# A change to a kernel

A Trainium2 kernel in raw Bass. Each change is traced through the code before it is run; then its result is given, and at the end why.

## The inputs

From the reference program:

~~~python
D_MODEL = 1024
BATCH = 1
SEQ = 1024
DEPTH = 1
DEC_BATCH = 8
DEC_SEQ = 1
PAST_LEN = 4096
PAGE_SIZE = 128
D_MIX = D_MODEL
NSA_WIDTH = D_MIX // 2
SSM_WIDTH = D_MIX - NSA_WIDTH
HEAD_DIM = 64
N_HEADS = NSA_WIDTH // HEAD_DIM
N_KV = 2
GQA = N_HEADS // N_KV
KV_WIDTH = N_KV * HEAD_DIM
N_BRANCH = 3
CMP_BLOCK = 32
SEL_BLOCK = 64
CMP_PER_SEL = SEL_BLOCK // CMP_BLOCK
N_SEL = 16
WINDOW = 512
WIN_QBLOCK = 128
SEL_QCHUNK = 32
SSM_GROUP = 16
N_SSM_GROUPS = SSM_WIDTH // SSM_GROUP
SSM_STATE = 64
N_BUCKETS = 32
MAX_DISTANCE = 128
N_MEM = 256
MEM_HEADS = 4
MEM_HEAD_DIM = 128
MEM_WIDTH = MEM_HEADS * MEM_HEAD_DIM
D_FF = -(-(8 * D_MODEL) // (3 * 256)) * 256
EPS = 1e-6
NEG = -1e30
TINY = 1e-30
FORCE = 1e4
SCALE = HEAD_DIM ** -0.5
MEM_SCALE = MEM_HEAD_DIM ** -0.5
OFF_KVC = NSA_WIDTH
OFF_KVS = OFF_KVC + 2 * KV_WIDTH
OFF_KVW = OFF_KVS + 2 * KV_WIDTH
OFF_GATE = OFF_KVW + 2 * KV_WIDTH
OFF_U = OFF_GATE + N_HEADS * N_BRANCH
IN_COLS = OFF_U + SSM_WIDTH
~~~

The reference program's inputs, by name, type and shape:

~~~text
x_prompt: float32 [1, 1024, 1024]
x_sample: float32 [8, 1, 1024]
cache_kv_cmp: float32 [1, 320, 128, 2, 2, 64]
cache_kv_sel: float32 [1, 320, 128, 2, 2, 64]
cache_kv_win: float32 [1, 8, 512, 2, 2, 64]
state_ssm_re: float32 [1, 8, 32, 64]
state_ssm_im: float32 [1, 8, 32, 64]
cache_mem_kv: float32 [1, 8, 256, 2, 4, 128]
page_table: int32 [8, 32]
mem_prompt: float32 [1, 256, 1024]
w_in: float32 [1, 1024, 1816]
w_out: float32 [1, 1024, 1024]
norm_g: float32 [1, 6, 1024]
grp_norm_g: float32 [1, 1024]
cmp_pos: float32 [1, 2, 32, 64]
cmp_proj: float32 [1, 2, 64, 64]
rel_bias: float32 [32, 8]
ssm_a_re: float32 [1, 32, 64]
ssm_a_im: float32 [1, 32, 64]
ssm_b_re: float32 [1, 32, 64, 16]
ssm_b_im: float32 [1, 32, 64, 16]
ssm_c_re: float32 [1, 32, 16, 64]
ssm_c_im: float32 [1, 32, 16, 64]
ssm_d: float32 [1, 512]
ssm_log_dt: float32 [1, 32]
glu_w: float32 [1, 512, 512]
glu_b: float32 [1, 512]
mem_norm_g: float32 [1, 1024]
xq: float32 [1, 1024, 512]
xkv: float32 [1, 1024, 1024]
xo: float32 [1, 512, 1024]
ffn_wi: float32 [1, 1024, 5632]
ffn_wo: float32 [1, 2816, 1024]
~~~

## The kernel

This version passes the check below. Parts that the changes do not touch are left out, as marked.

~~~python
from contextlib import ExitStack
from math import log, pi
import numpy as np
import concourse.bass as bass
from concourse import mybir
F32 = mybir.dt.float32
F32R = mybir.dt.float32r
I32 = mybir.dt.int32
U32 = mybir.dt.uint32
ALU = mybir.AluOpType
ACT = mybir.ActivationFunctionType
X = mybir.AxisListType.X
# ... lines 13 to 15 left out
T = 1024
NT = T // P
DB = 8
TC = T + DB
CH = TC // 3
HD = 64
NH = 8
# ... lines 23 to 41 left out
NPAIR = 16
L4 = 4
NC = T // L4
# ... lines 45 to 57 left out
QS = 4
AHEAD = 2
NPM = AHEAD + 1
VL = T + P - 1
def bucket_ranges():
    n = np.arange(T)
    big = 16 + (np.log(np.maximum(n, 16).astype(np.float32) / 16) / log(8) * 16).astype(np.int32)
    b = np.where(n < 16, n, np.minimum(big, 31))
    return [(int(v), int(np.argmax(b == v)), int(T - 1 - np.argmax(b[::-1] == v))) for v in np.unique(b)]
def token_tile(i):
    return (i * P, P) if i < NT else (T, DB)
def attention_units():
    out = []
    for i in range(NT):
        out.append((i, 0, 0, 0, 4 * (i + 1)))
        for h in range(NH):
            out.append((i, h, 1, 0, P * (i + 1)))
            k0 = max(0, i - 4) * P
            out.append((i, h, 2, k0, P * (i + 1) - k0))
    return out
SUMS_AT = 2
LINE_AT = {SUMS_AT + 3 * n: n for n in range(4 * DB)}
BETWEEN = {a + 1: [("sT", n)] for a, n in LINE_AT.items()}
BETWEEN.update({SUMS_AT + 3 * 4 * DB + 1 + 2 * b: [("sP", b)] for b in range(DB)})
BETWEEN.update({122: ["sc"], 124: ["sps", "scT"], 127: ["sov", "ix1"], 130: ["ix2"]})
def ffn_items():
    items = []
    for grp in range(NGRP):
        for k in group_tiles(grp):
            items += [("g", k), ("u", k)]
        items += [("o", grp, m) for m in range(0, 8, 2)]
    return items
def group_tiles(grp):
    return range(grp * FG, min(NF, (grp + 1) * FG))
TAIL = [("glu", 0), ("gT", 0), ("gT", 1), ("gT", 2)] + [("n0", i) for i in range(4)]
TAIL += [("glu", 1), ("gT", 3)] + [("n0", i) for i in range(4, NT)]
TAIL += [("wT", b) for b in range(DB)] + [("gT", 4), "wS", ("gT", 5), ("glu", 2), "wP", ("gT", 6), "wO", ("gT", 7), ("glu", 3)]
TAIL += [("gT", n) for n in range(8, 2 * DB)]
KV_AT = {4: 1, 8: 2, 13: 3, 18: 5, 22: 6, 26: 7}
# ... lines 97 to 102 stand in the diff
    order = []
    for i in range(NT + 1 + LAG):
        if i <= NT:
            order.append((f"b{n}", i))
        if i == 1:
            order.append(("rs", n))
        if i >= LAG:
            order.append((f"f{n}", i - LAG))
    return order
def psum_plan():
    order = ["par"] + [("n1", i) for i in range(NT + 1)] + ["C", "h0"]
    order += [("in", m, c) for m in range(4, 6) for c in range(2)]
    order += [("mn", i) for i in range(2)]
    order += [("in", m, c) for m in range(6, 8) for c in range(2)]
    order += [("mk", c) for c in range(8)]
    order += [("SA", 0)]
    for j in range(NPAIR):
        order += ([("SA", j + 1)] if j + 1 < NPAIR else []) + [("SB", j)]
    for i in range(NT + 1):
        order += [("kv", i)] + ([("kT", i - 1)] if i else [])
    order += ["cproj"]
    order += [("in", m, c) for m in range(4) for c in range(2)]
    for j in range(NPAIR):
        order += [("V", j)] + ([("bt", j - 8)] if j >= 8 else [])
    order += ["ys", "st"] + [("sst", q) for q in range(4)]
    n = len(attention_units())
    for a in range(n + AHEAD + 1):
        if a < n:
            order.append(("SC", a))
        if AHEAD <= a < n + AHEAD:
            order.append(("TR", a - AHEAD))
        if a > AHEAD:
            order.append(("PV", a - AHEAD - 1))
        order += BETWEEN.get(a, [])
    for key in TAIL:
        order += [key + (0,), key + (1,)] if key[0] == "glu" else [key]
    order += ["gS"] + [("ss", c) for c in range(2)] + ["gP", "gO", "oT0", "oT1"]
    order += [("n0", NT)]
    order += [("wo", m, c) for m in range(8) for c in range(2)]
# ... lines 142 to 158 left out
def hymba_step(nc, x_prompt, x_sample, cache_kv_cmp, cache_kv_sel, cache_kv_win, state_ssm_re, state_ssm_im,
# ... lines 160 to 167 left out
    with ctx:
        def sb(name, shape, dt=F32):
            return ctx.enter_context(nc.sbuf_tensor(name, shape, dt))
        def sem(name):
            return ctx.enter_context(nc.semaphore(name))
        ident = sb("ident", [P, P])
# ... lines 174 to 204 left out
        A = sb("A", [P, 49504])
        def at(first, *shape):
            n = int(np.prod(shape))
            v = A[:, first:first + n]
            if len(shape) == 2:
                v = v.rearrange("p (a b) -> p a b", b=shape[1])
            elif len(shape) == 3:
                v = v.rearrange("p (a b c) -> p a b c", b=shape[1], c=shape[2])
            elif len(shape) == 4:
                v = v.rearrange("p (a b c d) -> p a b c d", b=shape[1], c=shape[2], d=shape[3])
            return v
        def exact(name, first, *shape, dt=F32R):
            v = nc.alloc_sbuf_tensor_at(name, [P, int(np.prod(shape))], dt, offset=arena_at + 4 * first)[:, :]
            if len(shape) == 2:
                v = v.rearrange("p (a b) -> p a b", b=shape[1])
            return v
        qT = at(26720, 4, TC)
        vkeep = at(8224, NT, 2 * P)
        kTd = exact("kTd", 14368, 2 * NKV, T, dt=F32)
        kH = exact("kH", 33056, 2 * NKV, T)
        kL = exact("kL", 14368, 2 * NKV, T)
        qS = exact("qS", 43296, QS, P)
        U2 = at(10272, NPAIR, NC)
        summ = at(0, DB, 2 * P)
        kcTs = at(2048, DB, P)
        vcs = at(3072, DB, P)
        hT = at(18464, KD, TC)
        wkv = at(26720, KD, KVC + NG)
        gring = [at(30848, ROWS * 256), at(4128, ROWS * 256), at(6176, ROWS * 256)]
        NS = 4
        wring = at(33056, NS, KD, P)
        xin = at(0, NT + 1, D)
        junk = at(10272, D)
        uTm = at(29792, 2, TC)
        kvst = at(47488, 2, KVC + NG)
        posP = at(43872, 256)
        cprod = at(44128, 2, 256)
        prow = at(44896, P)
        drow = at(45024, P)
        dtrow = at(49376, P)
        kvS = kvst[:, NT % 2, 0:KVC]
        H = at(0, NC + 1, 2, NPAIR)
        CP = at(37152, 2, NPAIR, 5, 32)
# ... lines 248 to 253 stand in the diff
        cc = at(26720 + 1024, 2, NPAIR, 16)
        q = at(26720 + 1536, 4, NPAIR, 16)
        craw = at(26720 + 2560, 8, HD)
        h0row = at(14368, 2, 2048)
        V8 = at(46000, VL)
        prm = at(47200, 16, NPAIR)
        st_rows = at(49280, P)
        sst_rows = at(0, 4 * D)
        r1 = at(44896, 16, 2, 2 * NPAIR)
        turn = A[:, 46400:46400 + 17 * 64].rearrange("p (n a b j) -> p n a b j", n=17, a=2, b=2)
        apw = at(44896 + 1024, 15, 2, NPAIR)
        us3 = at(42656, NPAIR, DB)
        h0T = at(42784, 2, NPAIR, DB)
        hs = at(43040, 2, NPAIR, DB)
        yF = at(44896, 4, TC)
        SQ = at(44896, 4, TC)
        RS = at(41280, TC)
        oF = at(0, 4, TC)
        junkR = at(26720, D)
        dtmp = at(26720 + D, 2, D)
        scr = at(42400, 512)
        junk2 = at(29792, D)
        BT = at(18464, NH, T)
        far = at(37152, NH, P)
        Pm = at(38176, NPM, T)
        PT = at(41248, 2, T)
        hank = at(30848, 2, T)
        qz = sb("qz", [P, DB, 64])
        oN = at(10272, NT, NH * HD)
        oNT = exact("oNT", 10240, NT * 4, P, dt=F32).rearrange("p (i k) t -> p i k t", k=4)
        oST = qz[:, 0:4, 0:DB]
        wK = at(26720, DB, 4, P)
        wV = at(14368, DB, 4, P)
        kTw = at(26720, DB, 512)
        Pw = at(9192, 512)
        PTw = at(9704, 4, 64)
        Pc = at(0, P)
        PcT = at(128, 64)
        score = at(192, 64)
# ... lines 293 to 351 left out
        def slot(key):
            s = U[key] % 4
            return PS[:, 2 * s:2 * s + 2, :].rearrange("p a b -> p (a b)")
# ... lines 355 to 358 left out
        win_row = nc.dram_tensor("new_window_row", [DB, 256], F32, kind="Internal").ap()
        q_row = nc.dram_tensor("sample_memory_queries", [DB, XH * P], F32, kind="Internal").ap()
        sel_row = nc.dram_tensor("new_selected_row", [DB, 256], F32, kind="Internal").ap()
        filled = sem("filled")
        emptied = [sem(f"emptied{s}") for s in range(4)]
        w_loaded = [sem(f"w_loaded{s}") for s in range(NS)]
        consts = sem("consts")
        params = sem("params")
        x_in = [sem(f"x_in{s}") for s in range(NT + 1)]
        wkv_in = sem("wkv_in")
        pos_in = sem("pos_in")
        pblk_zero = sem("pblk_zero")
        tab_in = sem("tab_in")
        s5_arg = sem("s5_arg")
        s5_fun = sem("s5_fun")
        win_stored = sem("win_stored")
        states_staged = sem("states_staged")
        res_stat2 = sem("res_stat2")
        res_inv = sem("res_inv")
        y_sq = sem("y_sq")
        y_sum = sem("y_sum")
        mem_stat = sem("mem_stat")
        on_stat = sem("on_stat")
        oF_ready = sem("oF_ready")
        mkv_out = sem("mkv_out")
        mkv_in = sem("mkv_in")
        weighted = sem("weighted")
        b_in = sem("b_in")
        c_in = sem("c_in")
        xn_ready = sem("xn_ready")
        rt_ready = sem("rt_ready")
        kv_stored = [sem(f"kv_stored{s}") for s in range(2)]
        kv_ready = sem("kv_ready")
        prod_ready = sem("prod_ready")
        rows_saved = sem("rows_saved")
        gat = [sem(f"gat{s}") for s in range(3)]
        posB_in = sem("posB_in")
        summ_ready = sem("summ_ready")
        pline_ready = sem("pline_ready")
        pt_in = sem("pt_in")
# ... lines 399 to 404 stand in the diff
        pc_ready = sem("pc_ready")
        phys_ready = sem("phys_ready")
        line_ready = sem("line_ready")
        v8_out = sem("v8_out")
        V64_in = sem("V64_in")
        hank_in = [sem(f"hank_in{s}") for s in range(2)]
        far_ready = sem("far_ready")
        k_hi = sem("k_hi")
        k_lo = sem("k_lo")
        q_hi = sem("q_hi")
        q_lo = sem("q_lo")
        c_raw = sem("c_raw")
        dve_gate = sem("dve_gate")
        exp_ready = sem("exp_ready")
        nbuf_in = sem("nbuf_in")
        vs_ready = sem("vs_ready")
        pw_raw = sem("pw_raw")
        pw_exp = sem("pw_exp")
        pw_ready = sem("pw_ready")
        oS_ready = sem("oS_ready")
        y_ready = sem("y_ready")
        gelu_ready = sem("gelu_ready")
        sq_ready = sem("sq_ready")
        m_ready = sem("m_ready")
        on_ready = sem("on_ready")
        x1_in = sem("x1_in")
        grow_in = sem("grow_in")
        res_stat = sem("res_stat")
        res_sum = sem("res_sum")
        res_norm = sem("res_norm")
        mem_in = sem("mem_in")
        mem_norm = sem("mem_norm")
        vm_in = sem("vm_in")
        kst_in = [sem(f"kst_in{s}") for s in range(DB)]
        qrow_ready = sem("qrow_ready")
        qrow_out = sem("qrow_out")
        qB_in = sem("qB_in")
        kq_ready = sem("kq_ready")
        kq_summed = sem("kq_summed")
        sx_raw = sem("sx_raw")
# ... lines 445 to 463 left out
        dve_own = sem("dve_own")
        act_own = sem("act_own")
        pool_own = sem("pool_own")
        def full(eng, key):
            eng.wait_ge(filled, U[key] + 1)
        def read_out(eng, key):
            eng.wait_ge(emptied[U[key] % 4], U[key] // 4 + 1)
        def free(ins, key):
            ins.then_inc(emptied[U[key] % 4], 1)
        class Own:
            def __init__(self, eng, s):
                self.eng, self.sem, self.n = eng, s, 0
            def step(self, ins):
                ins.then_inc(self.sem, 1)
                self.n += 1
            def settle(self):
                self.eng.wait_ge(self.sem, self.n)
            def then(self, ins):
                self.step(ins)
                self.settle()
# ... lines 484 to 529 left out
        def _(sp):
# ... lines 531 to 534 left out
            def state_parameters():
                with nc.allow_non_contiguous_dma(reason="rows of 16 numbers"):
                    for part, src in enumerate((ssm_b_re, ssm_b_im)):
                        sp.dma_start(braw[:, part], src[0].rearrange("(j a) p i -> (a p) j i", a=2)).then_inc(b_in, 16)
                for part, src in enumerate((ssm_c_re, ssm_c_im)):
                    sp.dma_start(craw[:, 4 * part:4 * part + 4],
                                 src[0].rearrange("(q g) i p -> (g i) q p", g=8)).then_inc(c_in, 16)
                for part, src in enumerate((state_ssm_re, state_ssm_im)):
                    sp.dma_start(h0row[0:DB, part], src[0].rearrange("b g p -> b (g p)")).then_inc(c_in, 16)
# ... lines 544 to 556 left out
            for it, (src, kt, _) in enumerate(stream):
# ... lines 558 to 575 left out
                elif it == first_glu:
                    sp.wait_ge(rows_saved, 64)
# ... lines 578 to 596 left out
        def _(pe):
# ... lines 598 to 602 left out
            def mm(out, lhsT, rhs, start=True, stop=True):
                return nc.tensor.matmul(out, lhsT=lhsT, rhs=rhs, start=start, stop=stop, skip_group_check=True)
            def tr(out, in_):
                b, n = in_.base_partition(), in_.shape[0]
                return nc.tensor.transpose(out, in_, ident[b:b + n, b:b + n])
            def add_tr(out, in_, start, stop):
                return nc.tensor.matmul(out, lhsT=in_, rhs=ident[:, :], is_transpose=True, start=start, stop=stop,
# ... lines 610 to 615 left out
            def dense(stage, tiles, kts, rhs):
                for m in tiles:
# ... lines 618 to 622 left out
                    for n, kt in enumerate(kts):
                        w = next_weights()
                        for kk in range(kt):
                            r = rhs(k)
                            for c in range(3):
                                ins = mm(outs[c], w[:, kk], r[:, c * CH:(c + 1) * CH], k == 0, k == last)
# ... lines 629 to 631 left out
            def exact_products(outs, wh, wl, xh, xl, first, last):
                for n, (w, x) in enumerate(((wl, xh), (wh, xl), (wh, xh))):
                    for c in range(3):
                        ins = mm(outs[c], w, x[:, c * CH:(c + 1) * CH], first and n == 0, last and n == 2)
# ... lines 636 to 650 left out
            def kv_transposes(i):
# ... lines 652 to 655 left out
                for c in range(2):
                    ins = mm(s[:, 256 + 4 * c:260 + 4 * c], cprod[:, i % 2, c * P:(c + 1) * P], block_of[:, :])
# ... lines 658 to 666 left out
            for part in range(2):
                for j in range(NPAIR):
                    c = (part * NPAIR + j) * DB
                    ins = tr(s[:, c:c + DB], h0row[0:DB, part, j * P:(j + 1) * P])
# ... lines 671 to 683 left out
            for c in range(8):
                w = next_weights()
                s = open_(("mk", c))
                for i in range(2):
                    for k in range(KD):
                        ins = mm(s[:, i * P:(i + 1) * P], memT[:, k, i * P:(i + 1) * P], w[:, k], k == 0, k == KD - 1)
                ins.then_inc(filled, 1)
            def s5_matrices(j):
                s = open_(("SA", j))
                for part in range(2):
                    tr(s[:, part * P:(part + 1) * P], WT[:, part, j])
                for l in range(L4):
                    for part in range(2):
                        ins = mm(s[32 * l:32 * l + 32, 512 + 32 * l:640], WT[:, part, j, 96:P],
                                 CP[:, part, j, 0:L4 - l].rearrange("p k c -> p (k c)"), part == 0, part == 1)
                ins.then_inc(filled, 1)
            pe.wait_ge(s5_built, 1)
            pe.wait_ge(u_moved, 1)
            s5_matrices(0)
            for j in range(NPAIR):
                if j + 1 < NPAIR:
                    s5_matrices(j + 1)
                read_out(pe, ("SA", j))
                s = open_(("SB", j))
                for part in range(2):
                    mm(s[:, part * NC:(part + 1) * NC], Wm[j % 2][:, part], U2[:, j])
                for part in range(2):
                    mm(s[:, 512 + part * DB:512 + (part + 1) * DB], Wm[j % 2][96:P, part], us3[96:P, j])
                mm(s[:, 528:528 + NC], Tm[j % 2], U2[:, j]).then_inc(filled, 1)
            pe.wait_ge(wkv_in, 16)
            for i in range(NT + 1):
                c0, n = token_tile(i)
                s = open_(("kv", i))
                for k in range(KD):
                    mm(s[0:n, 0:512], hT[:, k, c0:c0 + n], wkv[:, k, 0:512], k == 0, k == KD - 1)
                    ins = mm(s[0:n, 512:KVC + NG], hT[:, k, c0:c0 + n], wkv[:, k, 512:KVC + NG], k == 0, k == KD - 1)
                ins.then_inc(filled, 1)
                if i:
                    kv_transposes(i - 1)
            read_out(pe, ("kT", NT - 1))
            s = open_("cproj")
            mm(s[:, 0:32], pblk[:, 0], csum[:, 0])
            mm(s[0:32, 32:32 + P], csum[:, 1], pblk[:, 1]).then_inc(filled, 1)
# ... lines 727 to 736 stand in the diff
                    pe.wait_ge(hank_in[h % 2], 16 * (h // 2 + 1))
                    s = open_(("bt", h))
                    for c in range(2):
                        ins = mm(s[:, c * 512:(c + 1) * 512], flip[:, :], hank[:, h % 2, c * 512:(c + 1) * 512])
                    ins.then_inc(filled, 1)
            pe.wait_ge(hs_ready, 1)
            s = open_("ys")
            for j in range(NPAIR):
                q, m = j % 4, j // 4
                for part in range(2):
                    ins = mm(s[32 * q:32 * q + 32, m * DB:(m + 1) * DB], CP[:, part, j, 0], hs[:, part, j],
                             part == 0, part == 1)
            ins.then_inc(filled, 1)
            s = open_("st")
            tr(s[0:32, 0:P], H[:, NC].rearrange("p a j -> p (a j)")).then_inc(filled, 1)
            for q in range(4):
                s = open_(("sst", q))
                for n in range(8):
                    r = q * 8 + n
                    ins = tr(s[0:DB, n * P:(n + 1) * P], hs[:, r // NPAIR, r % NPAIR])
                ins.then_inc(filled, 1)
            def compressed_branch(key):
                if key[0] == "sT":
                    n = key[1]
                    pe.wait_ge(weighted, n + 1)
                    s = open_(key)
                    for c in range(2):
                        for r in range(ROWS):
                            ins = add_tr(s[:, c * P:(c + 1) * P], gring[n % 3][:, r * 256 + c * P:r * 256 + (c + 1) * P],
                                         r == 0, r == ROWS - 1)
                    ins.then_inc(filled, 1)
                elif key[0] == "sP":
                    b = key[1]
                    pe.wait_ge(summ_ready, b + 1)
                    s = open_(key)
                    mm(s[:, 0:P], pblk[:, 0], summ[:, b, 0:P])
                    mm(s[:, P:2 * P], summ[:, b, P:2 * P], pblk[:, 1]).then_inc(filled, 1)
                elif key == "sc":
                    read_out(pe, ("sP", DB - 1))
# ... lines 776 to 778 left out
                    for b in range(DB):
                        ins = mm(s[0:64, 0:P], qz[:, b], kcTs[:, b], b == 0, b == DB - 1)
                    ins.then_inc(filled, 1)
                elif key == "sps":
                    pe.wait_ge(pc_ready, 1)
                    s = open_(key)
                    mm(s[0:64, 0:P], same[:, :], Pc[0:64]).then_inc(filled, 1)
# ... lines 786 to 788 left out
                elif key == "sov":
                    read_out(pe, "scT")
                    s = open_(key)
                    for b in range(DB):
                        ins = mm(s[:, b * 8:b * 8 + 8], vcs[:, b], PcT[:, b * 8:b * 8 + 8])
# ... lines 794 to 798 left out
                elif key == "ix2":
                    read_out(pe, "ix1")
                    s = open_(key)
                    mm(s[0:SL, 0:64], spread[:, :], p15[0:SLOTS]).then_inc(filled, 1)
            n_at = len(AT)
            for a in range(n_at + AHEAD + 1):
                if a < n_at:
# ... lines 806 to 808 left out
                    if br == 0:
                        for h in range(NH):
                            lo, c = 64 * (h % 2), 512 * (h % 2) + h // 2 * CB
                            ins = mm(s[:, c:c + nk], qT[lo:lo + 64, h // 2, i * P:(i + 1) * P],
                                     kcT[lo:lo + 64, h // GQ, 0:nk])
                    else:
# ... lines 815 to 820 left out
                        for c in range(0, nk, 512):
                            w = min(512, nk - c)
                            mm(s[:, c:c + w], qS[:, u % QS], kL[:, n, k0 + c:k0 + c + w], True, False)
                            ins = mm(s[:, c:c + w], qS[:, u % QS], kH[:, n, k0 + c:k0 + c + w], False, True)
# ... lines 825 to 839 left out
                if t >= 0:
# ... lines 841 to 844 left out
                    if br == 0:
                        for h in range(NH):
                            g = h // GQ
                            ins = mm(s[:, h * HD:(h + 1) * HD], PT[0:nk, t % 2, h * P:(h + 1) * P],
                                     vc[0:nk, g * HD:(g + 1) * HD])
                    else:
                        tiles, c = nk // P, (br - 1) * P + g * HD
                        for n in range(tiles):
                            ins = mm(s[:, 0:HD], PT[:, t % 2, n * P:(n + 1) * P], vkeep[:, k0 // P + n, c:c + HD],
# ... lines 854 to 866 left out
            def sample_tail(key):
                if key[0] == "glu":
                    dense("glu", [key[1]], [4], lambda k: yF[:, k])
# ... lines 870 to 887 left out
                elif key == "wS":
# ... lines 889 to 891 left out
                    for b in range(DB):
                        ins = mm(s[0:64, 0:512], qz[:, b], kTw[:, b], b == 0, b == DB - 1)
# ... lines 894 to 900 left out
                elif key == "wO":
                    read_out(pe, "wP")
                    s = open_("wO")
                    for b in range(DB):
                        for j in range(4):
                            ins = mm(s[:, b * 8:b * 8 + 8], wV[:, b, j], PTw[:, j, b * 8:b * 8 + 8], j == 0, j == 3)
# ... lines 907 to 912 left out
            for b in range(DB):
                for half in range(2):
                    ins = mm(s[0:64, half * 512:half * 512 + 4 * SK], qz[:, b],
# ... lines 916 to 918 left out
            for c in range(2):
                s = open_(("ss", c))
                for n in range(2 - c):
                    for k in range(4):
                        c0 = (2 * c + n) * CH
                        ins = mm(chunked(("ss", c))[:, n], ones[:, :], SQ[:, k, c0:c0 + CH], k == 0, k == 3)
# ... lines 925 to 933 left out
            for n in range(2 * DB):
                b, g = n // 2, n % 2
                c = b * 8 + 4 * g
                for r in range(ROWS):
                    ins = mm(s[64 * g:64 * g + 64, c:c + 4], Vs[0:SK, n, r], PTs[0:SK, r, c:c + 4],
# ... lines 939 to 973 left out
            def residual(n):
# ... lines 975 to 977 left out
                for i in range(NT + 1 + LAG):
                    if i <= NT:
                        residual_transposes(n, i)
                    if i == 1:
                        pe.wait_ge(y_sum, 7 * n)
                        s = open_(("rs", n))
                        for k in range(NT + 1):
                            c0, r = token_tile(k)
                            ins = mm(s[0:r, k:k + 1], ysum[n][:, c0:c0 + r], ones[:, 0:1])
# ... lines 987 to 1011 left out
            def sample_memory(key):
                if key == "xR":
# ... lines 1014 to 1016 left out
                    for h in range(XH):
                        ins = tr(s[0:DB, h * P:(h + 1) * P], q2T[:, h, T:TC])
# ... lines 1019 to 1031 left out
                elif key == "xO":
# ... lines 1033 to 1035 left out
                    for a in range(2):
                        for i in range(2):
                            for j in range(4):
                                ins = mm(s[32 * j:32 * j + 32, a * 512:(a + 1) * 512], PTxs[:, i], Vm[:, 4 * a + j, i],
# ... lines 1040 to 1050 left out
            for i in range(NT + 3):
                if i < NT:
                    s = open_(("XS", i))
                    for h in range(XH):
                        ins = mm(s[:, h * NM:(h + 1) * NM], q2T[:, h, i * P:(i + 1) * P], mkT[:, h])
# ... lines 1056 to 1063 left out
                if i >= 3:
# ... lines 1065 to 1067 left out
                    for h in range(XH):
                        for c in range(2):
                            ins = mm(s[:, h * P:(h + 1) * P], mkv[:, c, 512 + h * P:512 + (h + 1) * P],
# ... lines 1071 to 1080 left out
            for it, tile in enumerate(ffn):
                pe.wait_ge(w_lo, NWO + it + 1)
                wh, wl = wH[it % 2], wL[it % 2]
                if tile[0] != "o":
# ... lines 1085 to 1091 left out
                    continue
# ... lines 1093 to 1112 left out
        def _(pool):
            own = Own(pool, pool_own)
            g = nc.gpsimd
            own.step(g.memset(ident[:, :], 0.0))
# ... lines 1117 to 1122 left out
            own.settle()
            g.affine_select(out=ident[:, :], in_=ident[:, :], compare_op=ALU.not_equal, fill=1.0, base=0,
# ... lines 1125 to 1134 left out
            own.settle()
# ... lines 1136 to 1141 left out
            own.settle()
# ... lines 1143 to 1150 left out
            for bucket, d0, d1 in bucket_ranges():
                own.step(g.tensor_copy(V8[0:NH, T - 1 - d1:T - d0],
                                       tab[:, bucket:bucket + 1].to_broadcast([NH, d1 - d0 + 1])))
            own.step(g.memset(V8[0:NH, T:VL], NEG))
            own.settle()
            pool.dma_start(bias_dram, V8[0:NH]).then_inc(v8_out, 16)
            pool.wait_ge(v8_out, 16)
            pool.dma_start(V64[:, :], bass.AP(bias_dram.tensor, T - 1 - WIN, [[0, DB], [VL, NH], [1, WIN + 1]]))\
                .then_inc(V64_in, 16)
            for i in range(NT + 1):
                pool.wait_ge(kv_ready, i + 1)
                if i < NT:
                    rows = slice(i * P, (i + 1) * P)
                    k = kvst[:, i % 2]
                    done = kv_stored[i % 2]
                    pool.dma_start(p_kv_cmp[0, 0, rows].rearrange("s c g d -> s (c g d)"), k[:, 0:256]).then_inc(done, 16)
                    pool.dma_start(p_kv_sel[0, 0, rows].rearrange("s c g d -> s (c g d)"), k[:, 256:512]).then_inc(done, 16)
                    if i >= NT - WIN // P:
                        w = slice(i * P - (T - WIN), (i + 1) * P - (T - WIN))
                        pool.dma_start(p_kv_win[0, 0, w].rearrange("s c g d -> s (c g d)"), k[:, 512:768]).then_inc(done, 16)
                else:
                    pool.dma_start(s_kv_cmp[0, :, 0].rearrange("b c g d -> b (c g d)"), kvS[0:DB, 0:256]).then_inc(rows_saved, 16)
                    pool.dma_start(s_kv_sel[0, :, 0].rearrange("b c g d -> b (c g d)"), kvS[0:DB, 256:512]).then_inc(rows_saved, 16)
                    pool.dma_start(sel_row, kvS[0:DB, 256:512]).then_inc(rows_saved, 16)
                    pool.dma_start(win_row, kvS[0:DB, 512:768]).then_inc(rows_saved, 16)
            def bias_rows(h):
                pool.dma_start(hank[:, h % 2], bass.AP(bias_dram.tensor, h * VL, [[1, P], [1, T]]))\
# ... lines 1178 to 1202 left out
            for h in range(2, NH):
                full(pool, ("bt", h - 2))
                bias_rows(h)
            full(pool, ("bt", NH - 1))
# ... lines 1207 to 1216 left out
            read_out(pool, ("bt", NH - 1))
            for h in range(NH):
                g.affine_select(out=far[:, h], in_=BT[:, h, T - P - WIN:T - WIN], compare_op=ALU.is_gt, fill=NEG,
# ... lines 1220 to 1270 left out
            pool.wait_ge(rows_saved, 64)
            pool.wait_ge(kv_stored[0], 16 * (2 * 4 + 2))
            pool.wait_ge(kv_stored[1], 16 * (2 * 4 + 2))
        @block.scalar
        def _(act):
            own = Own(act, act_own)
            a_ = nc.scalar
            def f(out, in_, func=ACT.Copy, **kw):
                return a_.activation(out, in_, func, **kw)
# ... lines 1280 to 1288 left out
            act.dma_start(drow[0:NPAIR].rearrange("j (l c) -> j l c", l=L4),
                          bass.AP(ssm_d.tensor, 0, [[32, NPAIR], [0, L4], [1, 32]])).then_inc(params, 16)
# ... lines 1291 to 1309 left out
            for half in range(2):
                for part in range(2):
                    s = slot("C")[0:HD, part * 512:part * 512 + 512]\
                        .rearrange("p (q g i) -> p q g i", g=2, i=16)[:, :, half]
                    ins = f(cc[64 * half:64 * half + 64, part], s)
                    free(ins, "C") if half and part else own.step(ins)
# ... lines 1316 to 1334 left out
                read_out(act, ("mk", c))
            act.dma_start(p_mem_kv[0, 0].rearrange("(i p) c h d -> p i (c h d)", p=P), mkv_new).then_inc(mkv_out, 16)
            def s5_out(j):
                key = ("SA", j)
                full(act, key)
                if j >= 2:
                    full(act, ("SB", j - 2))
                s = slot(key)
                own.step(f(Wm[j % 2].rearrange("p a c -> p (a c)"), s[:, 0:256]))
                for l in range(L4):
                    ins = f(Tm[j % 2][32 * l:32 * l + 32, 32 * l:P], s[32 * l:32 * l + 32, 512 + 32 * l:640])
                    free(ins, key) if l == L4 - 1 else own.step(ins)
            for j in range(NPAIR):
                s5_out(j)
            for i in range(NT + 1):
                n = token_tile(i)[1]
                full(act, ("kv", i))
                if i >= 2:
                    u = i // 2
                    act.wait_ge(kv_stored[i % 2], 16 * (2 * u + max(0, u - 2)))
                    act.wait_ge(prod_ready, i - 1)
                    full(act, ("kT", i - 2))
                f(kvst[0:n, i % 2, 0:KVC], slot(("kv", i))[0:n, 0:KVC]).then_inc(kv_ready, 1)
                free(f(gates[0:n, i], slot(("kv", i))[0:n, KVC:KVC + NG], ACT.Sigmoid), ("kv", i))
                if i >= 1:
                    kt = i - 1
                    key = ("kT", kt)
                    full(act, key)
                    s = slot(key)[:, 0:256].rearrange("p (a t) -> p a t", a=2)
                    for half in range(2):
                        for g in range(NKV):
                            own.step(f(kTd[64 * half:64 * half + 64, g::NKV, kt * P:(kt + 1) * P], s[64 * g:64 * g + 64]))
                    free(f(csum[:, :, 4 * kt:4 * kt + 4], slot(key)[:, 256:264].rearrange("p (a t) -> p a t", a=2)), key)
            full(act, "cproj")
            for half in range(2):
                for g in range(NKV):
                    own.step(f(kcT[64 * half:64 * half + 64, g], slot("cproj")[64 * g:64 * g + 64, 0:32]))
            free(f(vc[:, :], slot("cproj")[0:32, 32:32 + P]), "cproj")
            for m in range(4):
# ... lines 1374 to 1382 stand in the diff
            act.wait_ge(own.sem, own.n)
            act.sem_inc(states_staged, 1)
            for q_ in range(4):
                key = ("sst", q_)
                full(act, key)
                free(f(sst_rows[0:DB, q_ * D:(q_ + 1) * D], slot(key)[0:DB]), key)
            for q_ in range(4):
                read_out(act, ("sst", q_))
            act.sem_inc(states_staged, 1)
            def softmax_rows(n, src_ready, stat, x, s, scale=SC):
                act.wait_ge(src_ready, n)
                f(x, x, ACT.Exp, bias=st[0:s, 33:34], scale=scale, accum_out=st[0:s, 34:35]).then_inc(stat, 1)
            def compressed_branch(key):
                if key[0] == "sP":
                    b = key[1]
                    full(act, key)
                    own.step(f(kcTs[:, b], slot(key)[:, 0:P]))
                    free(f(vcs[:, b], slot(key)[:, P:2 * P]), key)
                elif key == "sps":
                    softmax_rows(1, pw_raw, pw_exp, Pc[0:64], 64)
                elif key == "scT":
                    full(act, key)
                    free(f(PcT, slot(key)[:, 0:64]), key)
                elif key == "sov":
                    full(act, key)
                    free(f(osT[:, 0], slot(key)[:, 0:64]), key)
                elif key == "ix1":
                    full(act, key)
                    free(f(p15[0:SLOTS], slot(key)[0:SLOTS, 0:64]), key)
            def weights_hi(n):
                item, it = split[n]
                act.wait_ge(w_loaded[it % NS], 16 * (it // NS + 1))
                if n >= 2:
                    full(act, last_unit(split[n - 2][0]))
                size = group_size(item)
                f(parts_at(n)[0][:, 0:size], wRaw[:, it % NS, 0:size]).then_inc(w_hi, 1)
            act.wait_ge(y_ready, 1)
            f(yF, yF, ACT.Gelu_apprx_tanh).then_inc(gelu_ready, 1)
            act.wait_ge(states_out, 64)
# ... lines 1422 to 1508 left out
            for k in range(4):
                f(mH[k][:, 0:T].rearrange("p (i t) -> p i t", t=P), oNT[:, :, k]).then_inc(m_hi, 1)
# ... lines 1511 to 1523 left out
            f(mAH[:, :, T:TC], oST).then_inc(mt_hi, 1)
# ... lines 1525 to 1648 left out
        def _(dve):
# ... lines 1650 to 1653 left out
            def cmul(out_re, out_im, a, b, t, neg_im=False):
# ... lines 1655 to 1658 left out
                own.settle()
# ... lines 1660 to 1666 left out
                own.settle()
# ... lines 1668 to 1715 left out
            own.settle()
            own.step(tt(prm[:, 9], prm[:, 9], prm[:, 10], ALU.add))
            own.step(v.tensor_scalar(prm[:, 11], ab[:, 0], -1.0, None, ALU.add))
            own.settle()
# ... lines 1720 to 1724 left out
            own.settle()
            own.step(tt(prm[:, 12], prm[:, 12], prm[:, 13], ALU.add))
            own.step(tt(prm[:, 14], prm[:, 14], prm[:, 15], ALU.subtract))
            own.settle()
            own.step(tt(co[:, 0], prm[:, 12], prm[:, 9]))
            own.step(tt(co[:, 1], prm[:, 14], prm[:, 9]))
            own.settle()
# ... lines 1732 to 1739 left out
            own.settle()
            own.step(v.tensor_copy(tinyf[:, 1:2], tiny[:, 1:2]))
            own.step(v.tensor_copy(tinyf[:, 2:3], tiny[:, 2:3]))
            own.settle()
            own.step(v.tensor_scalar(tinyf[:, 3:4], tinyf[:, 1:2], 4.0, None, ALU.mult))
            own.settle()
            for k in range(4):
                own.step(v.tensor_scalar(tinyf[:, 4 + k:5 + k], tinyf[:, 3:4], float(k), None, ALU.add))
            own.settle()
# ... lines 1749 to 1758 left out
            own.step(v.memset(CP, 0.0))
# ... lines 1760 to 1767 left out
            for l in range(L4):
                pw = apow[:, L4 - 1 - l]
# ... lines 1770 to 1772 left out
            def states_in(m):
                for c in range(2):
                    read_out(dve, ("in", 4 + m, c))
                for q_ in range(4):
                    src = uTm[32 * q_:32 * q_ + 32, m % 2]
                    for l in range(L4):
                        own.step(v.tensor_copy(U2[32 * l:32 * l + 32, 4 * m + q_], src[:, l:T:L4]))
                    own.step(v.tensor_copy(us3[96:P, 4 * m + q_], src[:, T:TC]))
                own.settle()
                v.tensor_copy(uS[:, m], uTm[:, m % 2, T:TC]).then_inc(uT_ready, 1)
            states_in(0)
            read_out(dve, "C")
            for k in range(5):
# ... lines 1786 to 1792 left out
                cmul(halves(lambda g: CP[:, 0, :, k, 16 * g:16 * g + 16]),
                     halves(lambda g: CP[:, 1, :, k, 16 * g:16 * g + 16]),
# ... lines 1795 to 1801 left out
            own.then(v.memset(H[:, 0], 0.0))
            for j in range(NPAIR):
# ... lines 1804 to 1806 left out
                own.step(v.tensor_copy(H[:, 1:NC + 1, :, j].rearrange("p c a -> p a c"),
                                       s[:, 0:512].rearrange("p (a c) -> p a c", a=2)))
                own.step(v.tensor_copy(hs[:, :, j], s[:, 512:528].rearrange("p (a b) -> p a b", a=2)))
                free(v.scalar_tensor_tensor(U2[:, j], U2[:, j], d_rows[:, j:j + 1], s[:, 528:528 + NC],
                                            ALU.mult, ALU.add), key)
            read_out(dve, ("SB", NPAIR - 1))
            own.settle()
# ... lines 1814 to 1826 left out
            own.settle()
# ... lines 1828 to 1830 left out
            Hm = H[:, 1:NC + 1].rearrange("p (m n) a j -> p m n a j", n=16)
            for n, power in enumerate([(apow[:, 4, 0], apow[:, 4, 1]), (apow[:, 5, 0], apow[:, 5, 1])]
                                      + [apw_(n) for n in range(15)]):
                own.step(v.tensor_copy(turn[:, n, 0, 0], power[0]))
                own.step(v.tensor_copy(turn[:, n, 1, 1], power[0]))
                own.step(v.tensor_copy(turn[:, n, 1, 0], power[1]))
                own.step(v.tensor_scalar(turn[:, n, 0, 1], power[1], -1.0, None, ALU.mult))
            own.settle()
            def advance(dst, src, n, m):
                shape = [P, m, 2, 2 * NPAIR]
                mat = turn[:, n].rearrange("p a b j -> p a (b j)").unsqueeze(1).to_broadcast(shape)
                own.then(tt(r1[:, 0:m],
                            src.rearrange("p m b j -> p m (b j)").unsqueeze(2).to_broadcast(shape), mat))
                own.then(tt(dst, dst, r1[:, 0:m, :, 0:NPAIR], ALU.add))
                own.then(tt(dst, dst, r1[:, 0:m, :, NPAIR:], ALU.add))
            kv_rows(0)
            for n in range(1, 16):
                advance(Hm[:, :, n], Hm[:, :, n - 1], 0, 16)
                if n in KV_AT:
                    kv_rows(KV_AT[n])
            for m in range(1, 16):
                advance(Hm[:, m:m + 1, 15], Hm[:, m - 1:m, 15], 1, 1)
            kv_rows(4)
            for n in range(15):
                advance(Hm[:, 1:16, n], Hm[:, 0:15, 15], 2 + n, 15)
                if 16 + n in KV_AT:
                    kv_rows(KV_AT[16 + n])
            sb4 = [P, NPAIR, DB]
            t = [r1[:, 2 * n:2 * n + 2].rearrange("p m a j -> p (m a j)").rearrange("p (j b) -> p j b", b=DB)
                 for n in range(4)]
            abr, abi = bcast(ab[:, 0], sb4), bcast(ab[:, 1], sb4)
            own.step(tt(t[0], h0T[:, 0], abr))
            own.step(tt(t[1], h0T[:, 1], abi))
            own.step(tt(t[2], h0T[:, 1], abr))
            own.step(tt(t[3], h0T[:, 0], abi))
            own.settle()
            own.step(tt(t[0], t[0], t[1], ALU.subtract))
            own.step(tt(t[2], t[2], t[3], ALU.add))
            own.settle()
            own.step(tt(hs[:, 0], hs[:, 0], t[0], ALU.add))
            own.step(tt(hs[:, 1], hs[:, 1], t[2], ALU.add))
# ... lines 1872 to 1877 stand in the diff
            for h in range(NH):
                g = h // GQ
                lo = 64 * (h % 2)
# ... lines 1881 to 1890 stand in the diff
                for l in range(L4):
                    ins = tt(yF[32 * q_:32 * q_ + 32, m, l:T:L4], slot(key)[32 * l:32 * l + 32, 0:NC],
                             U2[32 * l:32 * l + 32, j], ALU.add)
                    free(ins, key) if l == L4 - 1 else own.step(ins)
            full(dve, "ys")
            for m in range(4):
                ins = v.scalar_tensor_tensor(yF[:, m, T:TC], uS[:, m], cols[:, 68 + m:69 + m],
                                             slot("ys")[:, m * DB:(m + 1) * DB], ALU.mult, ALU.add)
                free(ins, "ys") if m == 3 else own.step(ins)
            read_out(dve, "ys")
            dve.sem_inc(y_ready, 1)
            def softmax_in(out, x, bias, release=None):
                ins = v.tensor_tensor_reduce(out=out, in0=x, in1=bias, scale=1.0, scalar=FLOOR, op0=ALU.add,
                                             op1=ALU.max, accum_out=st[0:64, 32:33])
                if release:
                    free(ins, release)
                    read_out(dve, release)
                v.tensor_scalar(st[0:64, 33:34], st[0:64, 32:33], -SC, None, ALU.mult).then_inc(pw_raw, 1)
            def softmax_out(n, x):
                dve.wait_ge(pw_exp, n)
                own.then(v.tensor_scalar(st[0:64, 35:36], st[0:64, 34:35], TINY, None, ALU.max))
                own.then(v.reciprocal(st[0:64, 36:37], st[0:64, 35:36]))
                return v.tensor_scalar(x, x, st[0:64, 36:37], None, ALU.mult)
            def weigh_line(n):
                k = n // DB
                dve.wait_ge(gat[n % 3], 16 * (n // 3 + 1))
                dve.wait_ge(posB_in, 32 * (k + 1))
                r = gring[n % 3].rearrange("p (r c g d) -> p (r c) g d", r=ROWS, c=2, g=2)
                tt(r, r, posB.rearrange("p r (c d) -> p (r c) d", c=2).unsqueeze(2)
                   .to_broadcast([P, 2 * ROWS, NKV, HD])).then_inc(weighted, 1)
            def add_line(n):
                k, b = n // DB, n % DB
                key = ("sT", n)
                full(dve, key)
                if k == 0:
                    free(v.tensor_copy(summ[:, b], slot(key)[:, 0:256]), key)
                else:
                    read_out(dve, ("sT", n - DB))
                    free(tt(summ[:, b], summ[:, b], slot(key)[:, 0:256], ALU.add), key)
                if k == 3:
                    read_out(dve, key)
                    dve.sem_inc(summ_ready, 1)
            def compressed_branch(key):
                if key == "sc":
# ... lines 1935 to 1938 left out
                    own.settle()
                    softmax_in(Pc[0:64], slot("sc")[0:64, 0:P], cbias[0:64], "sc")
                elif key == "sps":
# ... lines 1942 to 1950 left out
                    own.settle()
# ... lines 1952 to 1958 left out
                    own.settle()
# ... lines 1960 to 1962 left out
                    own.settle()
# ... lines 1964 to 1981 left out
            for a in range(n_at + AHEAD + 1):
# ... lines 1983 to 1997 left out
                if a < n_at:
# ... lines 1999 to 2005 left out
                    x0 = T - P - i * P
                    mx = st[:, r:r + 1]
                    start, done = -SC * FLOOR, 0
                    if br == 0:
                        pm = Pm[:, a % NPM, 0:NH * nk].rearrange("p (h n) -> p h n", n=nk)
                        for odd in range(2):
                            ins = tt(pm[:, 4 * odd:4 * odd + 4],
                                     s[:, 512 * odd:512 * odd + 4 * CB].rearrange("p (h n) -> p h n", n=CB)[:, :, 0:nk],
                                     BT[:, odd::2, x0 + CB - 1::CB][:, :, 0:nk], ALU.add)
                            free(ins, key) if odd else own.step(ins)
                        own.settle()
# ... lines 2017 to 2020 left out
                    else:
                        bias = BT[:, h, x0 + k0:x0 + k0 + nk]
# ... lines 2023 to 2032 left out
                if t + 1 >= 0 and t + 1 < n_at:
                    own.settle()
# ... lines 2035 to 2055 left out
                if t + 1 >= 0 and t + 1 < n_at:
                    own.settle()
# ... lines 2058 to 2092 left out
            own.settle()
# ... lines 2094 to 2099 left out
            own.settle()
# ... lines 2101 to 2122 left out
            own.then(tt(oF, oF, yF))
# ... lines 2124 to 2139 left out
            for k in range(4):
                dve.wait_ge(m_hi, 1 + k)
                own.step(tt(mAL[:, k, 0:T].rearrange("p (i t) -> p i t", t=P), oNT[:, :, k],
                            mH[k][:, 0:T].rearrange("p (i t) -> p i t", t=P), ALU.subtract))
            weights_lo(0)
            own.settle()
# ... lines 2146 to 2159 left out
            own.settle()
# ... lines 2161 to 2169 left out
            tt(mAL[:, :, T:TC], oST, mAH[:, :, T:TC], ALU.subtract).then_inc(m_lo, 1)
# ... lines 2171 to 2241 left out
            def sample_memory(key):
# ... lines 2243 to 2250 left out
                elif key == "xD":
                    full(dve, key)
                    for a in range(2):
                        for h in range(XH):
                            c = a * (XH * P + 4 * XH) + h * (P + 1)
                            ins = v.tensor_copy(q2T[:, h, T + 4 * a:T + 4 * a + 4], slot(key)[:, c:c + 109:36])
# ... lines 2257 to 2323 left out
_OUTPUTS = [(1, T, D), (DB, 1, D), (1, 1, T, 2, NKV, HD), (1, 1, T, 2, NKV, HD), (1, 1, WIN, 2, NKV, HD),
# ... lines 2325 to 2340 left out
~~~

## The check

Each version is built for the chip and then run in the instruction-level simulator with its race detector on. The run must end, and the outputs must be finite and agree with the reference within bounds. A version can fail by a data race, a semaphore race, a deadlock, NaN or inf, wrong values, a read of memory that it has not written, or a refusal by the build. The simulator fills memory that was never written with NaN and refuses most reads of bytes that still belong to an earlier tile.

## Change 1, to the kernel above

~~~diff
--- before.py
+++ after.py
@@ -97,6 +97,8 @@
 def unit_number(i, h, br):
     return i * (2 * NH + 1) + (2 * h + br if br else 0)
 LAG = 3
+EARLY = 10
+ACT_PAIRS = range(3, NPAIR, 2)
 SAMPLE_MEM = {0: ["xR"], NT: ["xS"], NT + 2: ["xP", "xO", "xD"]}
 MEM_SUMS = {3: [0], 4: [1], 5: [2, 3], 6: [4, 5], 7: [6, 7]}
 def residual_plan(n):
@@ -248,6 +250,8 @@
         Tm = [at(42272, P), at(43296, P)]
         Wm = [at(42400, 2, P), at(43424, 2, P)]
         posB = at(43872, ROWS, P)
+        state_rows = [at(c, 2, NC) for c in (45928, 46440, 46960, 47472, 47992, 48504, 42272, 43296, 43872, 44384)]
+        state_rows += [at(18464 + 5 * T + n * 2 * NC, 2, NC) for n in range(NPAIR - len(state_rows))]
         WT = at(44896, 2, NPAIR, P)
         bb = at(26720, 2, NPAIR, 16)
         braw = at(26720 + 512, 2, NPAIR, 16)
@@ -399,6 +403,8 @@
         s5_built = sem("s5_built")
         s5_states = sem("s5_states")
         hs_ready = sem("hs_ready")
+        rows_early = sem("rows_early")
+        rows_late = sem("rows_late")
         u_moved = sem("u_moved")
         uT_ready = sem("uT_ready")
         qz_ready = sem("qz_ready")
@@ -727,10 +733,16 @@
             dense("in", range(4), [KD], lambda k: hT[:, k])
             pe.wait_ge(s5_states, 1)
             for j in range(NPAIR):
+                if j < EARLY:
+                    pe.wait_ge(rows_early, j + 1)
+                else:
+                    pe.wait_ge(rows_late, j - EARLY + 1)
                 s = open_(("V", j))
+                if j in ACT_PAIRS:
+                    mm(s[:, 0:NC], ident[:, :], U2[:, j], True, False)
                 for part in range(2):
-                    ins = mm(s[:, 0:NC], CP[:, part, j, 1:5].rearrange("p k c -> p (k c)"), H[:, 0:NC, part, j],
-                             part == 0, part == 1)
+                    ins = mm(s[:, 0:NC], CP[:, part, j, 1:5].rearrange("p k c -> p (k c)"), state_rows[j][:, part],
+                             part == 0 and j not in ACT_PAIRS, part == 1)
                 ins.then_inc(filled, 1)
                 if j >= 8:
                     h = j - 8
@@ -1374,9 +1386,20 @@
                 dense_out("in", m, qT[:, m])
             own.settle()
             f(kH, kTd).then_inc(k_hi, 1)
-            for h in range(NH):
-                full(act, ("bt", h))
-                free(f(BT[:, h], slot(("bt", h))), ("bt", h))
+            for j in range(EARLY, NPAIR):
+                f(state_rows[j], H[:, 0:NC, :, j].rearrange("p c a -> p a c")).then_inc(rows_late, 1)
+            for j in range(NPAIR):
+                if j in ACT_PAIRS:
+                    key = ("V", j)
+                    full(act, key)
+                    for l in range(L4):
+                        ins = f(yF[32 * (j % 4):32 * (j % 4) + 32, j // 4, l:T:L4], slot(key)[32 * l:32 * l + 32, 0:NC])
+                        free(ins, key) if l == L4 - 1 else own.step(ins)
+                if j >= 8:
+                    h = j - 8
+                    full(act, ("bt", h))
+                    free(f(BT[:, h], slot(("bt", h))), ("bt", h))
+            own.settle()
             full(act, "st")
             own.step(f(st_rows[0:32], slot("st")[0:32, 0:P]))
             free(f(tinyf[0:32, 8:9], slot("st")[0:32, 0:1]), "st")
@@ -1872,6 +1895,12 @@
             own.settle()
             dve.sem_inc(s5_states, 1)
             dve.sem_inc(hs_ready, 1)
+            full(dve, "cproj")
+            dve.wait_ge(kv_stored[0], 16 * (2 * 4 + 2))
+            dve.wait_ge(kv_stored[1], 16 * (2 * 4 + 2))
+            dve.wait_ge(rows_saved, 64)
+            for j in range(EARLY):
+                v.tensor_copy(state_rows[j], H[:, 0:NC, :, j].rearrange("p c a -> p a c")).then_inc(rows_early, 1)
             for m in range(4):
                 for c in range(2):
                     read_out(dve, ("in", m, c))
@@ -1881,10 +1910,9 @@
                 ins = v.tensor_copy(qz[64 * g:64 * g + 64].rearrange("p b c -> p (b c)")[:, h::72],
                                     qT[lo:lo + 64, h // 2, T:TC])
                 own.step(ins) if h < NH - 1 else ins.then_inc(qz_ready, 1)
-            dve.wait_ge(kv_stored[0], 16 * (2 * 4 + 2))
-            dve.wait_ge(kv_stored[1], 16 * (2 * 4 + 2))
-            dve.wait_ge(rows_saved, 64)
             for j in range(NPAIR):
+                if j in ACT_PAIRS:
+                    continue
                 key = ("V", j)
                 full(dve, key)
                 q_, m = j % 4, j // 4
~~~

### Trace

1. The diff, hunk by hunk.
 - Constants: `EARLY = 10`; `ACT_PAIRS` = 3, 5, 7, 9, 11, 13, 15.
 - `state_rows`: ten views of 512 columns in arena gaps, six more from 18464 + 5·1024 = 23584.
 - Two semaphores, `rows_early` and `rows_late`.
 - PE: before each `("V", j)` it waits on one of them. The moving operand becomes `state_rows[j][:, part]` instead of strided `H`. For `ACT_PAIRS` an identity matmul over `U2[:, j]` opens the group.
 - ACT: copies `H` to rows 10 to 15 after `k_hi`, evacuates the `ACT_PAIRS` into `yF`, interleaves the `bt` copies, then settles.
 - DVE: after `s5_states` it waits for `cproj`, the kv stores and `rows_saved`, then copies rows 0 to 9.
 - DVE: the three waits leave their old place, and the pair loop skips `ACT_PAIRS`.

2. Early rows against other tenants. Rows 0 and 1 are 45928 to 46952, rows 2 and 3 are 46960 to 47984, rows 4 and 5 are 47992 to 49016. `r1` is 44896 to 45920, `apw` 45920 to 46400, `turn` 46400 to 47488, `prm` 47200 to 47456, `kvst` 47488 to 49072. `turn`, `apw` and `prm` belong to DVE work that `own.settle()` closes before the new copies. Is `kvst` still being stored by DMA? Full counts `16 * (2 * 4 + 2)` on both store semaphores and `rows_saved` 64 precede the copies, so no. PE reads of `kvst` in the transposes end before `cproj` is filled.

3. Rows 6 to 9: 42272 to 42784, 43296 to 43808, 43872 to 44384, 44384 to 44896. These cover `Tm`, `Wm`, `us3` (42656 to 42784), `posP` and `cprod` (44128 to 44640). PE reads of them precede `cproj`, which DVE waits for with `full(dve, "cproj")`. `h0T` and `hs` (42784 to 43296) are missed exactly. `posB` also starts at 43872, and the lines that first load it are left out, so its ordering against rows 8 and 9 cannot be closed from what is printed.

4. `yF` over the early rows. `yF[:, m]` starts at 44896 + 1032m: 44896, 45928, 46960, 47992. Pair 3 writes m = 0, which holds no row. Pairs 4 to 7 write m = 1 over rows 0 and 1, after V4 was filled; V0 and V1 come earlier on PE. Pair 8 onward overwrites rows 2 and 3, and pair 12 onward rows 4 and 5. Matmuls complete in program order according to the Trainium skill's TensorE page, so `filled` for a later unit covers the earlier reads.

5. Late rows: 23584 to 26656, which is `BT` heads 5, 6, 7 and part of `hT` (18464 to 26720). `hT` was last read by the `in` tiles 0 to 3, which ACT has evacuated. `BT` head 5 is written after `full(act, ("bt", 5))`, which follows V13 on PE, past rows 10 and 11. Head 6 follows V14, past rows 12 and 13; head 7 follows V15. These destinations hold up.

6. The source of the late rows. ACT executes `f(state_rows[j], H[:, 0:NC, :, j]...)` for j = 10 to 15. Who wrote `H`, and what orders ACT after that? DVE writes `H` in the `SB` evacuation and then in every `advance`. The last loop, `for n in range(15): advance(Hm[:, 1:16, n], ...)`, rewrites `H` at n = 0 to 14. Only after it come the `hs` additions, `own.settle()` and `dve.sem_inc(s5_states, 1)`.

7. ACT's waits on the way. In the kv loop it waits `prod_ready` up to 7 (i = 8 gives `i - 1` = 7), `kv_stored`, and `full` of `kv` and `kT`. Then come `full(act, "cproj")`, four `dense_out("in", m, ...)`, `own.settle()`, which is ACT's own semaphore, and the `kH` copy. No `wait_ge(s5_states, ...)` stands in this stretch.

8. Could `filled` carry the order indirectly? On PE, `dense("in", range(4), ...)` is issued before `pe.wait_ge(s5_states, 1)`. Filling the `in` units therefore does not imply `s5_states`. Slot recycling there waits on `emptied` of kv, kT, cproj and earlier `in` units, which ACT releases.

9. Could the kv products carry it? `KV_AT` = {4: 1, 8: 2, 13: 3, 18: 5, 22: 6, 26: 7}. The last, `kv_rows(7)`, runs after `advance` with n = 10 of the final loop (16 + 10 = 26). Even if `kT` 7 waits for that product, the advances for n = 11, 12, 13 and 14 come later on DVE with nothing for ACT to wait on. For n = 14 they write `H` at block indices 1 + 16m + 14, m = 1 to 15, thus 31, 47, up to 255, all inside `H[:, 0:NC]`. ACT reads those same columns for pairs 10 to 15.

10. Could the new DVE part close it? `rows_early` is waited for by PE only, and at V0, after the dense work. ACT's first wait on a V unit, `full(act, ("V", 3))`, stands after the six copies. The weight stream's waits and the body of `dense_out` are left out; neither has a printed link to `s5_states`. The old code had no such need: PE alone read `H` here, after waiting for `s5_states`.

11. Does timing help? PE runs 4·8·3 = 96 matmuls of 344 columns after `cproj`, so DVE probably finishes first and the values may be right. That is not an order: the Trainium skill says the engines are independent and synchronise only through semaphores.

12. Remaining places. The identity group opens with `True, False`, and the later parts have start False because `part == 0 and j not in ACT_PAIRS` is False; stop falls on part 1. `ident` is 128 by 128 and `U2[:, j]` has 256 columns, so the sum equals the former DVE add. ACT reads PSUM and writes SBUF in 32-partition blocks, which is legal.

13. Progress. ACT takes V3, V5, V7, bt0, V9, bt1, and so on, while DVE takes V0, V1, V2, V4, and so on. That matches PE's order per slot, and no cycle appears. `gelu` is on ACT after `act.wait_ge(own.sem, own.n)`, which counts the `st_rows` copy issued behind ACT's last `yF` write, and after `y_ready`, so both writers of `yF` are covered.

14. Forecast. The missing order between DVE's last `advance` writes to `H` and ACT's six reads is the one fault found on printed lines, and a race detector should meet it at row 10. The unseen `posB` load is a smaller doubt of the same kind. Shapes, arithmetic and progress hold, so a data race is the expected failure unless a left-out line orders ACT behind the state scan.

Verdict before the run: it fails with a data race (chance of passing: 14 in 100).

### Result

The version failed with a data race.

~~~text
RaceCondition: Single-core race (core 0)
READ(A) without proper synchronization with prior op WRITE(A) which is DVE instruction #618, but this READ is only synchronized with DVE instructions through #615.
Prior Instruction I-15417 : DVE TensorTensor wait:S[dve_own]>=564 out=[dt.float32@A_set+896:[[49504, 128], [512, 15], [1, 32]]] in=[dt.float32@A_set+896:[[49504, 128], [512, 15], [1, 32]], dt.float32@A_set+44912:[[49504, 128], [32, 30], [1, 16]]] op=AluOpType.add  update:S[dve_own]++1
Current Instruction I-12632 : ACT Activation out=[dt.float32@A_set+23584:[[49504, 128], [1, 512]]] in=[dt.float32@A_set+10:[[49504, 128], [16, 2], [32, 256]], 0, 1, 0] func=ActivationFunctionType.Copy  update:S[rows_late]++1
~~~

## Trying a fix

Steps 6 to 9 found this. A+896 is `H` block 28, the n = 11 `advance`, DVE #618. The Activation reads pair 10 from A+10 into row 10 at 23584, ordered only through #615. ACT needs the settled scan's `s5_states` before its six copies.

~~~diff
--- before.py
+++ after.py
@@ -1387,4 +1387,5 @@
             own.settle()
             f(kH, kTd).then_inc(k_hi, 1)
+            act.wait_ge(s5_states, 1)
             for j in range(EARLY, NPAIR):
                 f(state_rows[j], H[:, 0:NC, :, j].rearrange("p c a -> p a c")).then_inc(rows_late, 1)
~~~

DVE raises `s5_states` after `own.settle()`, so the wait orders all six copies behind every `advance`. The count 1 serves PE and ACT alike, since neither wait consumes it. No deadlock shows: ACT has already evacuated the kv and `in` units, and the printed scan needs nothing later from it. The remaining risk is a hidden second race, chiefly the unseen `posB` load over rows 8 and 9. Chance of passing: 80 in 100.

The patched version passed the check.

The run confirms that the wait gives ACT's six copies the order they lacked, and that no further fault hid behind it in the simulator; the patched version was not run on a chip. The patch cures the fault and keeps the change whole. It gives up only the chance for those copies to start before the scan settles, which was the fault itself. The forecast's doubt about the `posB` load over rows 8 and 9 did not show.

## Why change 1 failed

The deciding rule is in the Trainium skill's architecture page: engines run in parallel and synchronise only through semaphores. Before the change PE alone read `H` for these products, after `pe.wait_ge(s5_states, 1)`; the change moved the first read of pairs 10 to 15 to ACT and left that wait on PE. A chip could read half-scanned states, so harm is possible there; not run.

The trace in hindsight. The forecast was right. Steps 6 to 9 decided it, and they hold: ACT's links to DVE stop at `kv_rows(7)`, and the advances for n = 11 to 14 follow unordered.

Step 11's "DVE probably finishes first" was a guess, which neither run settles. Step 3 left the `posB` load open and step 10 the bodies of the weight stream and `dense_out`. The failure shows that those give no order to this read. The patched version keeps rows 8 and 9 where they were and passed, so the simulator found no race with `posB`; the order of that load still rests on lines that are left out.

To carry over. When a copy of a buffer moves to another engine, check that this engine's read is ordered after the last write, by its own wait on the semaphore that marks it or by a chain of waits through other engines that reaches that write. Here the indirect links ended at an earlier point of the producer's interleaved loop.
